# A change to a kernel

A Trainium2 kernel in raw Bass. Each change is traced through the code before it is run; then its result is given, and at the end why.

## The inputs

From the reference program:

~~~python
D_MODEL = 1024
BATCH = 1
SEQ = 256
DEPTH = 1
CHUNK = 64
Q_BLOCK = 128
SB_HEAD_DIM = 64
SB_HEADS = D_MODEL // 128
SB_WIDTH = SB_HEADS * SB_HEAD_DIM
SSM_WIDTH = D_MODEL // 2
SSM_GROUP = 16
SSM_GROUPS = SSM_WIDTH // SSM_GROUP
SSM_STATE = 64
N_MEM = 256
XA_HEADS = 4
XA_HEAD_DIM = D_MODEL // XA_HEADS
D_FF = 11 * D_MODEL // 4
CONV_WIDTH = 3
RMS_EPS = 1e-6
IN_WIDTH = 3 * SB_WIDTH + SSM_WIDTH + 2 * D_MODEL
DEPTH_2 = 2
GRID_W = 64
CTX_LEN = 256
N_MIXERS = 2
N_HEADS = 8
HEAD_DIM = D_MODEL // N_HEADS
N_GROUPS = 4
EXPERTS_PER_GROUP = 8
N_EXPERTS = N_GROUPS * EXPERTS_PER_GROUP
TOP_K = 2
D_EXPERT = D_MODEL // 2
MOE_BLOCK = 128
N_MOD = 6
EPS = 1e-6
_drawn_inputs = setup_inputs
def setup_inputs(seed=0):
    out = dict(first_inputs(seed))
    for name, value in second_inputs(seed + 1).items():
        if name != "x":
            out[name + "_2"] = value
    return out
def setup_inputs(seed=0):
    import zlib
    import numpy as np
    out = dict(_drawn_inputs(seed))
    spreads = {}
    factors = {'b_gate': 8.0,
     'ssm_a_re': 8.0,
     'ssm_b_re': 3.762,
     'ssm_b_im': 3.493,
     'ssm_c_re': 3.444,
     'ssm_c_im': 3.526,
     'ssm_b_glu': 8.0,
     'ffn_conv_b': 6.322,
     'ctx_2': 3.96,
     'c_ctx_2': 5.771,
     'ada_b_2': 2.747,
     'norm_mix_2': 3.159,
     'norm_ffn_2': 3.941,
     'onorm_a_2': 8.0}
    for name, (base, spread) in spreads.items():
        noise = np.random.default_rng([zlib.crc32(name.encode()), seed]).standard_normal(out[name].shape)
        drawn = base * np.exp(spread * noise) if base else spread * noise
        out[name] = jnp.asarray(drawn.astype(out[name].dtype))
    for name, factor in factors.items():
        out[name] = (out[name] * factor).astype(out[name].dtype)
    return out
~~~

## The kernel

This version passes the check below. Parts that the changes do not touch are left out, as marked.

~~~python
from contextlib import ExitStack
import concourse.bass as bass
from concourse import mybir
from concourse.alu_op_type import AluOpType as ALU
F32 = mybir.dt.float32
U32 = mybir.dt.uint32
I32 = mybir.dt.int32
ACT = mybir.ActivationFunctionType
AX = mybir.AxisListType
P = 128
T = 256
TT = T // P
D = 1024
KC = D // P
RING = 4
EXTRA = 4
SLOT = 4096
# ... lines 18 to 21 left out
SB_HEADS, SB_DIM = 8, 64
# ... lines 23 to 26 left out
D_FF = 2816
FC = D_FF // P
NH = 8
N_EXP, N_GRP, E_GRP = 32, 4, 8
D_EXP = 512
GRID_W = 64
# ... lines 33 to 40 stand in the diff
          "ex_added": "added", "ada_added": "added", "rt_full": "logits", "dg_full": "logits",
          "rn_x_squared": "x_squared_or_flipped", "dl_flipped": "x_squared_or_flipped",
# ... lines 43 to 60 left out
class Counter:
    def __init__(self, sem, step=1):
        self.sem, self.step, self.count, self.base = sem, step, 0, 0
    def tick(self):
        self.count += self.step
        return self.step
    def at(self, k):
        return self.base + self.step * k
class Kit:
    def __init__(self, nc, ctx, io):
        self.nc, self.ctx, self.io = nc, ctx, io
        self.counters, self.names = {}, {}
        self.tiles, self.issued, self.used = [], 0, 0
# ... lines 74 to 83 stand in the diff
        n = self.names[name] = self.names.get(name, 0) + 1
        return name if n == 1 else f"{name}_{n}"
    def sb(self, name, shape, dt=F32, ctx=None):
        return (ctx or self.ctx).enter_context(self.nc.sbuf_tensor(self.unique(name), shape, dt))
    def ps(self, name, shape, ctx, dt=F32):
        return ctx.enter_context(self.nc.psum_tensor(self.unique(name), shape, dt))
    def counter(self, name, step=1):
        name = SHARED.get(name, name)
        if name not in self.counters:
            self.counters[name] = Counter(self.ctx.enter_context(self.nc.semaphore(name)), step)
        return self.counters[name]
# ... lines 95 to 98 left out
    def queue(self, *parts, slot=None):
        g = len(self.tiles)
        if slot is None:
            slot = min(range(RING), key=lambda i: self.latest[i])
# ... lines 103 to 112 left out
    def no_extra_slots(self):
        self.ring[RING:] = [None] * EXTRA
    def issue(self, sp, done, until=None):
        while self.issued < (len(self.tiles) if until is None else until):
            g = self.issued
            slot, before = self.slot[g], self.before[g]
# ... lines 119 to 125 stand in the diff
                    dst = dst.rearrange("p (a n) -> p a n", a=shape[0])
                sp.dma_start(dst, src).then_inc(self.landed[slot], 16)
            self.issued += 1
    def tile(self, eng, g, a):
        slot = self.slot[g]
        eng.wait_ge(self.landed[slot], self.need[g])
        words = sum(s[0] * s[1] for _, s, _ in self.tiles[g])
        return self.ring[slot][:, 0:words].rearrange("p (a n) -> p a n", a=a)
# ... lines 134 to 137 left out
def queue_columns(K, w, n_total, n=512):
# ... lines 139 to 163 left out
def stage_setup(K):
# ... lines 165 to 168 left out
    K.cols, pieces, at = {}, [], 0
    for name, a in rows:
        K.cols[name] = at
# ... lines 172 to 176 left out
    K.params = K.sb("params", [P, n_tiles * P])
    K.ident = K.sb("ident", [P, P])
    K.ones = K.sb("ones", [P, P])
    K.incl = K.sb("incl", [P, 2, P])
    K.after = K.sb("after", [P, P])
    K.xT = K.sb("xT", [P, KC, T])
# ... lines 183 to 188 stand in the diff
    turned, moved = K.counter("rows_turned"), K.counter("rows_moved")
    squared, rooted, inverted, scaled, chunked = (K.counter(n) for n in (
        "norm_squared", "norm_rooted", "hn_inverted", "norm_scaled", "rt_rowed"))
    with K.stage() as st:
# ... lines 193 to 196 left out
        ps = K.ps("setup_ps", [P, 2, 512], st)
        n_ps = K.ps("setup_normed", [P, KC // 2, 2, T], st)
        gain = lambda c: K.col("norm_mix_pre", c)
# ... lines 200 to 211 left out
        def _(act):
# ... lines 213 to 222 left out
            act.activation(root[:, 0:TT], root[:, 0:TT], ACT.Sqrt, bias=K.epsb[:, :]).then_inc(rooted.sem, rooted.tick())
            act.wait_ge(inverted.sem, inverted.at(1))
            act.activation(n_rows[:, 1, :], x_rows[:, 1, :], ACT.Copy, scale=root[:, 1:2]).then_inc(scaled.sem, scaled.tick())
# ... lines 226 to 290 left out
    def __init__(self, K, rows, raw, dst, gain, shift=None):
        self.K, self.rows, self.raw, self.dst, self.gain, self.shift = K, rows, raw, dst, gain, shift
    def load(self, eng, dram):
        landed = self.K.counter("rows_landed", 16)
        eng.dma_start(self.rows, dram.rearrange("(a p) d -> p a d", p=P)).then_inc(landed.sem, landed.tick())
    def begin(self, st):
        K = self.K
        self.landed, self.turned, self.moved = K.counter("rows_landed", 16), K.counter("rows_turned"), K.counter("rows_moved")
        self.squared, self.summed, self.rooted, self.normed = (K.counter(n) for n in (
            "norm_squared", "norm_summed", "norm_rooted", "norm_scaled"))
        self.ps = K.ps("rows_ps", [P, 2, 512], st)
    def turn(self, pe):
        pe.wait_ge(self.landed.sem, self.landed.count)
        for q in range(TT * KC // 4):
            if q >= 2:
                pe.wait_ge(self.moved.sem, self.moved.at(q - 1))
            for j in range(4):
                a, c = divmod(4 * q + j, KC)
                mm = pe.transpose(self.ps[:, q % 2, j * P:(j + 1) * P], self.rows[:, a, c * P:(c + 1) * P], self.K.ident[:, :])
            mm.then_inc(self.turned.sem, self.turned.tick())
    def sum(self, pe):
        for c in range(KC):
            if c % 4 == 0:
                pe.wait_ge(self.squared.sem, self.squared.at(c // 4 + 1))
            mm = pe.matmul(self.ps[:, 0, 0:T], self.K.ones[:, :], self.dst[:, c, :], start=c == 0, stop=c == KC - 1)
        mm.then_inc(self.summed.sem, self.summed.tick())
# ... lines 317 to 335 left out
        K = self.K
        own = K.own["dve"]
# ... lines 338 to 344 left out
def stage_norm(K, src, dst, gain, shift=None, residual=None, post=None):
    nc = K.nc
    squared, summed, rooted, normed = (K.counter(n) for n in ("norm_squared", "norm_summed", "norm_rooted", "norm_scaled"))
    own = K.own["dve"]
# ... lines 349 to 388 left out
    def __init__(self, K, rooms, post, dst, pre, shift=None):
        self.K, self.post, self.dst, self.pre, self.shift = K, post, dst, pre, shift
        self.sq, self.g = rooms
    def begin(self, st):
        K = self.K
# ... lines 394 to 442 left out
        K = self.K
        ones, last = K.ones[:, :], KC - 1
# ... lines 445 to 485 left out
        own = self.K.own["dve"]
# ... lines 487 to 538 left out
def stage_linear_renorm(K, src, rn, mem=None, fill=None):
    nc = K.nc
    full, free = K.products, K.counter("linear_free")
    g0 = K.used
    with K.stage() as st:
        ps = K.ps("linear_ps", [P, KC // 2, 2, T], st)
# ... lines 545 to 548 left out
        at = lambda c: ps[:, c % 4, c // 4, :]
# ... lines 550 to 605 left out
    K.used = g0 + (4 if fill else 2)
def linear_stage(K, src, n_chunks, evac, kc=KC, per_tile=4, n=T, beside=None, token_major=()):
    nc = K.nc
    full, free = K.products, K.counter("linear_free")
    g0 = K.used
    tiles = -(-n_chunks // per_tile)
    banks = 4
    with K.stage() as st:
        ps = K.ps("linear_ps", [P, banks, 512], st)
# ... lines 615 to 619 left out
        def _(pe):
            q = 0
            for t in range(tiles):
# ... lines 623 to 626 left out
                for j in range(TT if tok else min(per_tile, n_chunks - t * per_tile)):
                    if q >= banks:
                        pe.wait_ge(free.sem, free.at(q - banks + 1))
# ... lines 630 to 640 left out
        def _(act):
            q = 0
            for t in range(tiles):
                if t in act_steps:
                    act_steps[t](act)
                for j in range(TT if t in token_major else min(per_tile, n_chunks - t * per_tile)):
# ... lines 647 to 649 left out
                    evac(act, t, j, ps[:, q % banks, 0:512 if t in token_major else n]).then_inc(free.sem, free.tick())
# ... lines 651 to 654 left out
    K.used = g0 + tiles
def stage_stick_breaking(K, qT, kT, v, oT):
    nc = K.nc
    W = T + P
    pairs = SB_HEADS // 2
    names = ("xa_scores", "sb_scaled", "sb_size", "sb_soft", "sb_masked", "sb_sums", "sb_arg", "sb_weights", "sb_causal", "xa_mixed", "xa_stored")
    scores, scaled, size, soft, masked, sums, arg, weights, causal, mixed, stored = (K.counter(x) for x in names)
    with K.stage() as st:
# ... lines 663 to 666 left out
        w = K.sb("sb_w", [P, 2, 2, W], ctx=st)
# ... lines 668 to 675 stand in the diff
        @block.tensor
        def _(pe):
# ... lines 678 to 693 left out
            def mix(i):
# ... lines 695 to 697 left out
                for h in range(2):
                    cols = slice(i * P + SB_DIM * h, i * P + SB_DIM * (h + 1))
                    o = o_ps[SB_DIM * h:SB_DIM * (h + 1), i % 2, :]
                    pe.matmul(o[:, 0:T], v[:, 0, cols], w[:, i % 2, h, 0:T], start=True, stop=False)
# ... lines 702 to 720 stand in the diff
            def softplus_part(i):
# ... lines 722 to 725 left out
                act.activation(zs[:, b], z_ps[:, :, 0:W], ACT.Copy, scale=SB_DIM ** -0.5).then_inc(scaled.sem, scaled.tick())
# ... lines 727 to 760 left out
        def _(dve):
# ... lines 762 to 783 left out
            for i in range(pairs):
                finish_arg(i)
# ... lines 786 to 792 stand in the diff
def exact_exp(K, dve, out, x, k, r, two_k):
    own = K.own["dve"]
# ... lines 795 to 815 left out
def ssm_params(K, S, st):
    io = K.io
    loads = K.counter("ssm_loads", 16)
    made, turned, moved, angle, waved = (K.counter(x) for x in ("ssm_made", "rows_turned", "rows_moved", "ssm_angle", "ssm_waved"))
# ... lines 820 to 829 left out
    ps = K.ps("ssm_ps", [P, 3, 512], st)
# ... lines 831 to 833 left out
    def first_turns(pe):
        pe.wait_ge(made.sem, made.at(1))
        pe.transpose(ps[:, 0, 0:ST], ldr[:, :], K.ident[0:ST, 0:ST]).then_inc(turned.sem, turned.tick())
# ... lines 837 to 849 left out
    turn = 6.283185
    def angles(act):
        act.wait_ge(made.sem, made.at(2))
        act.activation(v(CO), v(PC), ACT.Sin, scale=turn).then_inc(angle.sem, angle.tick())
        act.activation(v(SI), v(PH), ACT.Sin, scale=turn).then_inc(angle.sem, angle.tick())
# ... lines 855 to 860 left out
    def programs(block):
# ... lines 862 to 896 left out
        def _(dve):
# ... lines 898 to 968 left out
            for h in range(2):
# ... lines 970 to 972 left out
                ins = tt(bx[r, 1, :, h, :], bb[r, 1], br[r, 1], ALU.add)
                if h == 0:
                    ins.then_inc(own.sem, own.tick())
                    dve.wait_ge(own.sem, own.count)
            ins.then_inc(made.sem, made.tick())
# ... lines 978 to 980 left out
            for which, dst in enumerate((S["sin"], S["cos"])):
                for i in range(ST):
                    ins = ts(dst[:, i, :], tm[:, :], s[:, PH, i:i + 1], None, ALU.mult)
                ins.then_inc(own.sem, own.tick())
# ... lines 985 to 1000 left out
def stage_ssm_scan(K, S, uT, yT):
# ... lines 1002 to 1004 left out
    with K.stage() as st:
# ... lines 1006 to 1008 left out
        zz = K.hT[:, 0:4, :].rearrange("p (b j) t -> p b j t", b=2)
# ... lines 1010 to 1016 stand in the diff
        def _(pe):
# ... lines 1018 to 1029 left out
            for n in range(ADA_FRONT):
                ada_multiply(pe, n)
# ... lines 1032 to 1041 stand in the diff
                r = slice(32 * (i % 4), 32 * (i % 4) + 32)
                o = yp[r, (i // 4) % 2, 0:T]
                for n, (c, a, j) in enumerate(((0, 0, 0), (2, 1, 1), (1, 1, 0), (1, 0, 1))):
                    mm = pe.matmul(o, S["cT"][:, c, i // 4, r], pz[:, i % 2, a, j, :], start=n == 0, stop=n == 3,
                                   tile_position=(0, 32 * (i % 4)))
                mm.then_inc(y_full.sem, y_full.tick())
        @block.vector
        def _(dve):
# ... lines 1050 to 1063 left out
            for i in range(ST):
# ... lines 1065 to 1076 left out
                for j in range(2):
                    ins = dve.tensor_tensor_scan(out=zz[:, b, j, :], data0=rr[:, b, :], data1=z[:, b, j, :],
                                                 initial=0.0, op0=ALU.mult, op1=ALU.add)
                ins.then_inc(scanned.sem, scanned.tick())
# ... lines 1081 to 1095 left out
        def _(act):
            ada_conditions(K, None, act)
            for i in range(ST):
                if i >= 2:
# ... lines 1100 to 1106 stand in the diff
        @block.sync
        def _(sp):
            K.issue(sp, K.used)
def stage_glu(K, yT, oT):
    gated = K.counter("glu_gated")
    sig = K.sb("glu_sig", [P, 4, T], ctx=K.part)
    free = K.counter("linear_free")
    def evac(act, t, j, ps):
        return act.activation(sig[:, j, :], ps, ACT.Sigmoid, bias=K.col("ssm_b_glu", j))
    def programs(block):
        @block.vector
        def _(dve):
            for j in range(4):
# ... lines 1120 to 1126 stand in the diff
    with K.stage() as st:
        tmp = K.sb("merge_tmp", [P, 2, 2, T], ctx=st)
        ps = K.ps("merge_ps", [P, 4, 512], st)
        block = st.enter_context(nc.Block())
        @block.tensor
        def _(pe):
            wa = K.tile(pe, g0, 4)
            ws = K.tile(pe, g0 + 1, 4)
            for c in range(KC):
                if c >= 4:
                    pe.wait_ge(took.sem, took.at(c - 3))
                for j, (w, o) in enumerate(((wa, o_attn), (ws, o_ssm))):
                    for k in range(4):
                        mm = pe.matmul(ps[:, c % 4, j * T:(j + 1) * T], w[:, k, c * P:(c + 1) * P], o[:, k, :],
                                       start=k == 0, stop=k == 3)
                mm.then_inc(full.sem, full.tick())
            K.done_at[g0] = K.done_at[g0 + 1] = full.count
# ... lines 1144 to 1150 stand in the diff
                                          gates[:, c:c + KC + 1:KC, :], ALU.mult).then_inc(took.sem, took.tick())
                dve.wait_ge(took.sem, took.at(c + 1))
                dve.tensor_tensor(dst[:, c, :], tmp[:, c % 2, 0, :], tmp[:, c % 2, 1, :], ALU.add)
        @block.scalar
        def _(act):
            mem.load(act, K.io["mem"][0])
        @block.sync
        def _(sp):
            K.issue(sp, g0 + 2)
    K.used = g0 + 2
def stage_cross(K, mem, qT, kT, v, oT):
# ... lines 1162 to 1164 left out
    full, free = K.products, K.counter("linear_free")
    g0 = K.used
    tiles = D // 512
    scores, peak, probs, normed, turned, moved, mixed, stored = (K.counter(x) for x in (
        "xa_scores", "xa_peak", "xa_probs", "xa_normed", "rows_turned", "rows_moved", "xa_mixed", "xa_stored"))
    with K.stage() as st:
# ... lines 1171 to 1176 left out
        t_ps = K.ps("xa_t", [P, 2, TT, T], st)
# ... lines 1178 to 1180 left out
        def _(pe):
            def values(n):
                t, j = divmod(n, TT)
                w = K.tile(pe, g0 + t, KC)
                if n >= 2:
                    pe.wait_ge(free.sem, free.at(n - 1))
# ... lines 1187 to 1198 left out
            def turn(h):
                pe.wait_ge(normed.sem, normed.at(h + 1))
                if h >= 2:
                    pe.wait_ge(moved.sem, moved.at(h - 1))
                for a in range(TT):
                    for m in range(TT):
                        mm = pe.transpose(t_ps[:, h % 2, m, a * P:(a + 1) * P], p[:, h % 2, a, m * P:(m + 1) * P], K.ident[:, :])
                mm.then_inc(turned.sem, turned.tick())
# ... lines 1207 to 1233 left out
        def _(dve):
            own = K.own["dve"]
            def softmax(h):
# ... lines 1237 to 1243 left out
                for a in range(TT):
                    ins = dve.tensor_scalar(p[:, h % 2, a, :], p[:, h % 2, a, :], sm[:, h, a:a + 1], None, ALU.mult)
                ins.then_inc(normed.sem, normed.tick())
# ... lines 1247 to 1258 left out
        def _(act):
# ... lines 1260 to 1266 left out
            def move_values(n):
                t, j = divmod(n, TT)
                act.wait_ge(full.sem, full.at(n + 1))
                act.activation(v[:, j, t * 512:(t + 1) * 512], v_ps[:, n % 2, :], ACT.Copy).then_inc(free.sem, free.tick())
            def move_turned(h):
# ... lines 1272 to 1274 left out
                act.activation(pT[:, h % 2, :, :], t_ps[:, h % 2, :, :], ACT.Copy).then_inc(moved.sem, moved.tick())
# ... lines 1276 to 1281 left out
            move_turned(XA_HEADS - 1)
        @block.sync
# ... lines 1284 to 1293 stand in the diff
        block = st.enter_context(nc.Block())
# ... lines 1295 to 1301 stand in the diff
                    pe.wait_ge(conved.sem, conved.at(2 * (c - 3)))
                for j in range(2):
                    for k in range(KC):
                        mm = pe.matmul(ps[:, c % 4, j * T:(j + 1) * T], w[:, j * KC + k, (c % per) * P:(c % per + 1) * P],
# ... lines 1306 to 1309 left out
        def _(act):
            context.load(act, K.io["ctx_2"][0])
            for c in range(FC):
# ... lines 1313 to 1315 left out
                for j in range(2):
                    act.activation(cv[:, c % 2, j, :], ps[:, c % 4, j * T:(j + 1) * T], ACT.Identity,
                                           scale=K.col("ffn_conv_w2", j * FC + c), bias=K.col("ffn_conv_b", j * FC + c)).then_inc(base.sem, base.tick())
# ... lines 1319 to 1321 left out
        def _(dve):
            own = K.own["dve"]
            for c in range(FC):
                dve.wait_ge(base.sem, base.at(2 * c + 2))
                for lag in (1, 2):
                    for j in range(2):
                        out = cv[:, c % 2, j, lag:T]
                        ins = dve.scalar_tensor_tensor(out=out, in0=ps[:, c % 4, j * T:(j + 1) * T - lag],
                                                       scalar=K.col(f"ffn_conv_w{2 - lag}", j * FC + c), in1=out,
                                                       op0=ALU.mult, op1=ALU.add)
                        if lag == 1:
                            ins.then_inc(own.sem, own.tick())
# ... lines 1334 to 1339 stand in the diff
                pool.wait_ge(gelued.sem, gelued.at(c + 1))
# ... lines 1341 to 1365 stand in the diff
                    context.sum(pe)
                for c in range(KC):
# ... lines 1368 to 1376 stand in the diff
                    i, j = divmod(f - turned, per)
# ... lines 1378 to 1385 stand in the diff
        def _(act):
            rn.square_x(act)
# ... lines 1388 to 1393 stand in the diff
            rn.roots(act)
# ... lines 1395 to 1404 stand in the diff
            setup(pool)
            rn.on_pool(pool)
        @block.sync
        def _(sp):
            K.issue(sp, g0 + tiles)
    K.used = g0 + tiles
def copy_to(dst):
    return lambda act, t, j, ps: act.activation(dst[:, 4 * t + j, :], ps, ACT.Copy)
# ... lines 1413 to 1423 stand in the diff
    for n in ("xa_wk", "xa_wq", "xa_wv", "xa_wo"):
        queue_columns(K, io[n][0], D)
# ... lines 1426 to 1434 stand in the diff
        proj = K.sb("proj", [P, 32, T], ctx=K.part)
        yT = K.sb("ssm_y", [P, 4, T], ctx=K.part)
        v = proj[:, 8:12, :].rearrange("p (a b) t -> p a (b t)", a=TT)
        ada_setup(K)
        with ExitStack() as banks:
# ... lines 1440 to 1451 left out
                K.ada["ps"], K.ada["t_ps"] = K.ps("ada_ps", [P, 512], banks), K.ps("ada_t", [P, 512], banks)
                stage_ssm_scan(K, S, proj[:, 12:16, :], yT)
            o_ssm = K.sb("o_ssm", [P, 4, T], ctx=K.part)
            o_attn = K.sb("o_attn", [P, 4, T], ctx=K.part)
            stage_glu(K, yT, o_ssm)
            stage_stick_breaking(K, proj[:, 0:4, :], proj[:, 4:8, :], v, o_attn)
# ... lines 1458 to 1464 stand in the diff
        stage_cross(K, memT, qT, kT, values, K.hT)
        stage_linear_renorm(K, K.hT, Renorm(K, (qT, kT), gain("norm_xa_post"), K.hT, gain("norm_ffn_pre")))
def first_block_ffn(K, setup, context, room, dst, pre, shift):
# ... lines 1468 to 1475 stand in the diff
def ada_products(t):
    q, kind = divmod(t, 3)
# ... lines 1478 to 1480 left out
def queue_ada(K, g):
    l, t = divmod(g, ADA)
    q, kind = divmod(t, 3)
    w = lambda k, c, n: K.io["ada_w_2"][l, k * P:(k + 1) * P, c:c + n]
    if kind < 2:
# ... lines 1486 to 1517 stand in the diff
    c, parts = K.ada["c"], K.ada["parts"]
    if dve:
        dve.memset(c[:, :, :], 0.0).then_inc(cleared.sem, cleared.tick())
        dve.tensor_reduce(parts[:, :], K.ident[:, :].rearrange("p (j r) -> p r j", j=4), AX.X,
                          ALU.add).then_inc(cleared.sem, cleared.tick())
    if act:
# ... lines 1524 to 1547 stand in the diff
        "norm_squared", "norm_summed", "norm_rooted", "hn_spread", "norm_scaled", "hn_done"))
    inverted = K.counter("hn_inverted")
    with K.stage() as st:
        sq = K.sb("hn_sq", [P, 2, n], ctx=st)
        r = K.sb("hn_r", [NH, n], ctx=st)
        ps = K.ps("hn_ps", [P, 3, 512], st)
        block = st.enter_context(nc.Block())
        @block.scalar
        def _(act):
            for h in range(NH):
                if h >= 2:
                    act.wait_ge(summed.sem, summed.at(h - 1))
                act.activation(sq[:, h % 2, :], t[:, h, 0:n], ACT.Square, scale=eps_scale ** 0.5).then_inc(squared.sem, squared.tick())
            act.wait_ge(summed.sem, summed.at(NH if eps is None else NH + 1))
            act.activation(r[:, :], ps[0:NH, 0, 0:n], ACT.Sqrt,
                           bias=K.epsb[0:NH, :] if eps is None else 0.0).then_inc(rooted.sem, rooted.tick())
        @block.tensor
        def _(pe):
            for h in range(NH):
                pe.wait_ge(squared.sem, squared.at(h + 1))
                pe.matmul(ps[0:NH, 0, 0:n], S["head_sum"][:, h, :], sq[:, h % 2, :], start=h == 0,
                          stop=eps is None and h == NH - 1,
                          skip_group_check=eps is not None).then_inc(summed.sem, summed.tick())
            if eps is not None:
                for t in range(n // P):
                    mm = pe.matmul(ps[0:NH, 0, t * P:(t + 1) * P], eps[:, t, :], K.ident[:, :], start=False, stop=True,
                                   skip_group_check=True)
                mm.then_inc(summed.sem, summed.tick())
            pe.wait_ge(inverted.sem, inverted.at(1))
            for h in range(NH):
                if h >= 2:
                    pe.wait_ge(scaled.sem, scaled.at(h - 1))
                pe.matmul(ps[:, 1 + h % 2, 0:n], K.ident[0:NH, h:h + 1].broadcast_to([NH, P]), r[:, :], start=True, stop=True).then_inc(spread.sem, spread.tick())
        @block.vector
        def _(dve):
            dve.wait_ge(rooted.sem, rooted.at(1))
# ... lines 1584 to 1611 left out
        own = K.own["pool"]
# ... lines 1613 to 1622 left out
BLK = 32
def front_schedule():
    yield "gates", 0, None
    first = [("solve", 0, j) for j in range(BLK - 1)]
# ... lines 1627 to 1684 left out
        own = K.own["dve"]
# ... lines 1686 to 1727 left out
    full = K.products
    g0 = K.used
# ... lines 1730 to 1740 left out
        ps = K.ps("dl_front", [P, 6, 512], st)
# ... lines 1742 to 1750 left out
        at = lambda d, h: 16 * d + 4 * (h % HG)
# ... lines 1752 to 1769 left out
                    mm.then_inc(dg["full"].sem, dg["full"].tick())
# ... lines 1771 to 1821 left out
                    mm.then_inc(dl["turned"].sem, dl["turned"].tick())
# ... lines 1823 to 1852 left out
                    act.wait_ge(dg["full"].sem, dg["full"].at(1))
                    for d in range(2):
                        act.activation(S["beta"][:, d], logits[:, 0, d], ACT.Sigmoid).then_inc(dg["took"].sem, dg["took"].tick())
                    act.wait_ge(dg["added"].sem, dg["added"].at(1))
# ... lines 1857 to 1902 left out
                    act.wait_ge(dl["turned"].sem, dl["turned"].at(h + 1))
# ... lines 1904 to 1921 left out
                    ins.then_inc(dg["added"].sem, dg["added"].tick())
# ... lines 1923 to 1985 left out
    K.used = g0 + 8
# ... lines 1987 to 2034 left out
        ps = K.ps("dl_ps", [P, 6, 512], st)
# ... lines 2036 to 2048 left out
        at = lambda d, h: 16 * d + 4 * (h % HG)
# ... lines 2050 to 2115 left out
                    mm.then_inc(dl["turned"].sem, dl["turned"].tick())
# ... lines 2117 to 2182 left out
                    act.wait_ge(dl["turned"].sem, dl["turned"].at(h + 1))
# ... lines 2184 to 2236 left out
    made, conved, free = K.counter("gc_made"), K.counter("conv_done"), K.counter("linear_free")
# ... lines 2238 to 2266 left out
    added, squared, scaled, weighed, full, sized, rooted, inverted, biased, moved_bias, rowed, shifted = (K.counter(x) for x in (
        "ada_added", "norm_squared", "norm_scaled", "rt_weighed", "rt_full", "norm_summed", "norm_rooted", "hn_inverted",
        "rt_biased", "rt_bias_moved", "rt_rowed", "rt_shifted"))
    tops, size, exps, chosen, counted, made = (K.counter(x) for x in (
        "rt_tops", "rt_size", "rt_exps", "rt_chosen", "rt_counted", "rt_made"))
    turned, moved = K.counter("rows_turned"), K.counter("rows_moved")
# ... lines 2273 to 2275 left out
        gain = lambda k: gains[:, k:k + 1]
# ... lines 2277 to 2288 left out
        sel = K.sb("rt_sel", [P, TT, 8], ctx=st)
# ... lines 2290 to 2295 left out
        t_ps = K.ps("rt_turn", [P, 4, 512], st)
# ... lines 2297 to 2451 left out
    own = K.own["dve"]
# ... lines 2453 to 2456 left out
    def step(ins):
        ins.then_inc(own.sem, own.tick())
# ... lines 2459 to 2467 left out
    step(dve.tensor_tensor_scan(out=start, data0=ones, data1=cap, initial=0.0, op0=ALU.mult, op1=ALU.add))
    step(dve.tensor_scalar(R["any_left"][:, :], sel[:, 0:1], float(SLOTS), None, ALU.is_gt))
    step(dve.scalar_tensor_tensor(out=where[:, :, 2, :], in0=left, scalar=4.0 * T, in1=place, op0=ALU.mult, op1=ALU.add))
# ... lines 2471 to 2486 left out
    step(dve.tensor_reduce(R["at"][:, :, :], where[:, :, 0:2, :], AX.X, ALU.add))
# ... lines 2488 to 2518 left out
def routing(K, part):
    R = {n: K.sb("route_" + n, [P, TT, N_EXP + 2], ctx=part) for n in ("place", "weight", "left")}
# ... lines 2521 to 2523 left out
    R["at"] = K.sb("route_at", [P, TT, 2], ctx=part)
# ... lines 2525 to 2531 left out
    fc, H, pairs = D_EXP // P, SLOTS, N_EXP // 2
    full = K.products
# ... lines 2534 to 2537 left out
     given_turned, back_moved, y0_moved, y1_moved, added) = (K.counter(x if x.startswith("rows") else "ex_" + x) for x in names)
    g0 = K.used
    UP1, UP3, Y0, Y1 = 1, 2, 3, 4
    tiles = 2 * T // P
    jobs = lambda p: (1, 2) if p == 0 else (p + 2,) if p + 2 <= tiles else ()
    step = lambda p, n: full.base + 4 * p + n + (2 if p else min(n, 2))
# ... lines 2544 to 2555 left out
        hid = K.sb("ex_hid", [P, 512], ctx=st)
# ... lines 2557 to 2927 left out
def second_block(K):
# ... lines 2929 to 2960 left out
    with ExitStack() as part:
        R = routing(K, part)
# ... lines 2963 to 2967 left out
    with ExitStack() as part:
        R = routing(K, part)
# ... lines 2970 to 3000 left out
def kernel(**inputs):
# ... lines 3002 to 3006 left out
    for name in INPUTS:
        a = np.ascontiguousarray(inputs[name])
        arrays[f"in_{name}"] = a
        io[name] = nc.dram_tensor(f"in_{name}", a.shape, mybir.dt.from_np(a.dtype), kind="ExternalInput").ap()
# ... lines 3011 to 3014 left out
~~~

## The check

Each version is built for the chip and then run in the instruction-level simulator with its race detector on. The run must end, and the outputs must be finite and agree with the reference within bounds. A version can fail by a data race, a semaphore race, a deadlock, NaN or inf, wrong values, a read of memory that it has not written, or a refusal by the build. The simulator fills memory that was never written with NaN and refuses most reads of bytes that still belong to an earlier tile.

## Change 1, to the kernel above

~~~diff
--- before.py
+++ after.py
@@ -33,8 +33,10 @@
 SLOTS = 64
 LAST = 2 * T - SLOTS
 ADA = 12
-ADA_SCAN = 18
 ADA_FRONT = 3
+SWEEP = 1024
+SWEEPS = 6 * D * KC // SWEEP
+SWEPT_UP = D_FF // P
 SHARED = {"dl_squared": "squared", "norm_squared": "squared", "dl_sized": "summed", "norm_summed": "summed",
           "dl_scaled": "scaled", "norm_scaled": "scaled", "merge_took": "taken", "down_taken": "taken", "dg_took": "taken",
           "rt_made": "made", "gc_made": "made", "ex_made": "made", "ex_silued": "activated", "ffn_gelued": "activated",
@@ -74,10 +76,10 @@
         self.slots = RING + EXTRA
         self.landed = [ctx.enter_context(nc.semaphore(f"slot{i}_landed")) for i in range(self.slots)]
         self.queued, self.latest = [0] * self.slots, [-1] * self.slots
-        self.slot, self.before, self.first_expert_tile = [], [], {}
+        self.slot, self.before, self.first_expert_tile, self.sweep_tiles = [], [], {}, []
         self.need = []
         self.products = self.counter("products")
-        self.done_at = {}
+        self.done_at, self.swept_at = {}, {}
         self.own = {n: Counter(ctx.enter_context(nc.semaphore(f"{n}_own_step"))) for n in ("dve", "act", "pool")}
         self.ring = [self.sb(f"ring{i}", [P, SLOT]) for i in range(RING)] + [None] * EXTRA
     def unique(self, name):
@@ -119,7 +121,10 @@
             if before >= done or self.ring[slot] is None:
                 break
             if before >= 0:
-                sp.wait_ge(self.products.sem, self.done_at[before])
+                if before in self.swept_at:
+                    sp.wait_ge(self.counter("ada_swept").sem, self.swept_at[before])
+                else:
+                    sp.wait_ge(self.products.sem, self.done_at[before])
             for off, shape, src in self.tiles[g]:
                 dst = self.ring[slot][:, off:off + shape[0] * shape[1]]
                 if len(src.shape) == 3:
@@ -183,6 +188,7 @@
     K.hT = K.sb("hT", [P, KC, T])
     K.rstd = K.sb("rstd", [P, T])
     K.epsb = K.sb("epsb", [P, 1])
+    K.cond = K.sb("cond", [P, KC])
     K.mods = [K.sb(f"mods{l}", [P, 2, 6 * KC]) for l in range(2)]
     K.gains = [K.sb(f"gains{l}", [P, 2, 2, KC]) for l in range(2)]
     loads, x_loads, made = K.counter("setup_loads", 16), K.counter("setup_x", 16), K.counter("setup_made")
@@ -668,8 +674,6 @@
         z_ps = K.ps("sb_z", [P, 2, 512], st)
         r_ps = K.ps("sb_r", [P, 2, 512], st)
         o_ps = K.ps("sb_o", [P, 2, 512], st)
-        ada_tiles = 2 * ADA - ADA_SCAN
-        ada_multiply, ada_turn, ada_move = ada_beside(K, ADA_SCAN, ada_tiles)
         block = st.enter_context(nc.Block())
         def causal_parts(t, b):
             return t[:, b, :, 0:P], t[:, b, :, T:W]
@@ -702,19 +706,12 @@
                     mm = pe.matmul(o[:, P:T], v[:, 1, cols], w[:, i % 2, h, T:W], start=False, stop=True)
                 mm.then_inc(mixed.sem, mixed.tick())
             make_scores(0)
-            ada_multiply(pe, 0)
             make_scores(1)
-            ada_multiply(pe, 1)
             for i in range(pairs):
                 sum_later(i)
                 if i + 2 < pairs:
                     make_scores(i + 2)
-                if i + 2 < ada_tiles:
-                    ada_multiply(pe, i + 2)
                 mix(i)
-            for n in range(pairs + 2, ada_tiles):
-                ada_multiply(pe, n)
-            ada_turn(pe, 1)
         @block.scalar
         def _(act):
             own = K.own["act"]
@@ -786,7 +783,6 @@
                 if 1 <= i < pairs - 1:
                     softplus(i + 1)
                 store(i)
-            ada_move(dve, 1, lambda out, x: dve.tensor_copy(out, x))
         @block.sync
         def _(sp):
             K.issue(sp, K.used)
@@ -1010,7 +1006,7 @@
         rr = K.hT[:, 4:6, :]
         bu = K.ps("ssm_bu", [P, 4, 512], st)
         yp = K.ps("ssm_yp", [P, 2, 512], st)
-        ada_multiply, ada_turn, ada_move = ada_beside(K, 0, ADA_SCAN)
+        ada_multiply, ada_turn, ada_move = ada_beside(K)
         silued, cleared = K.counter("ada_silued"), K.counter("ada_cleared")
         block = st.enter_context(nc.Block())
         @block.tensor
@@ -1032,10 +1028,10 @@
             for i in range(ST):
                 if i + 2 < ST:
                     make_drive(i + 2)
-                if i + ADA_FRONT < ADA_SCAN:
+                if i + ADA_FRONT < ADA:
                     ada_multiply(pe, i + ADA_FRONT)
                 if i + ADA_FRONT == ADA + 1:
-                    ada_turn(pe, 0)
+                    ada_turn(pe)
                 pe.wait_ge(back.sem, back.at(i + 1))
                 if i % 4 == 0 and i >= 8:
                     pe.wait_ge(y_skip.sem, y_skip.at(i // 4 - 1))
@@ -1100,7 +1096,7 @@
                     act.wait_ge(scanned.sem, scanned.at(i - 1))
                 act.activation(rr[:, i % 2, :], S["cos"][:, i, :], ACT.Identity, scale=0.0, bias=S["r"][:, i:i + 1]).then_inc(spread.sem, spread.tick())
                 if i + ADA_FRONT == ADA:
-                    ada_move(act, 0, lambda out, x: act.activation(out, x, ACT.Copy))
+                    ada_move(act)
             for c in range(4):
                 act.wait_ge(y_skip.sem, y_skip.at(c + 1))
                 act.activation(yT[:, c, :], yT[:, c, :], ACT.Gelu_apprx_tanh).then_inc(y_out.sem, y_out.tick())
@@ -1120,7 +1116,7 @@
                 dve.wait_ge(free.sem, free.at(j + 1))
                 dve.tensor_tensor(oT[:, j, :], yT[:, j, :], sig[:, j, :], ALU.mult).then_inc(gated.sem, gated.tick())
     linear_stage(K, yT, 4, evac, kc=4, beside=lambda st: ({}, {}, programs))
-def stage_merge(K, o_attn, o_ssm, gates, dst, mem, finish):
+def stage_merge(K, o_attn, o_ssm, gates, dst, mem):
     nc = K.nc
     full, took = K.products, K.counter("merge_took")
     g0 = K.used
@@ -1144,7 +1140,8 @@
         @block.vector
         def _(dve):
             own = K.own["dve"]
-            finish(dve)
+            added = K.counter("ada_added")
+            ada_finish(K, 0, K.ada["t_ps"], added, added.at(0))(dve)
             for c in range(KC):
                 dve.wait_ge(full.sem, full.at(c + 1))
                 dve.tensor_tensor(tmp[:, c % 2, :, :], ps[:, c % 4, :].rearrange("p (j t) -> p j t", j=2),
@@ -1284,10 +1281,12 @@
         def _(sp):
             K.issue(sp, g0 + tiles)
     K.used = g0 + tiles
-def stage_ffn_up(K, src, hid, context):
+def stage_ffn_up(K, src, hid, context, sweep):
     nc = K.nc
     full, base, conved, gelued, made = K.products, K.counter("conv_base"), K.counter("conv_done"), K.counter("ffn_gelued"), K.counter("ffn_made")
     g0, per = K.used, 2
+    of = [g for g in range(g0, len(K.tiles)) if g not in K.sweep_tiles]
+    tiles = of[FC // per] - g0
     with K.stage() as st:
         cv = K.sb("ffn_cv", [P, 2, 2, T], ctx=st)
         ps = K.ps("ffn_ps", [P, 4, 512], st)
@@ -1295,7 +1294,7 @@
         @block.tensor
         def _(pe):
             for c in range(FC):
-                g = g0 + c // per
+                g = of[c // per]
                 if c % per == 0:
                     w = K.tile(pe, g, 2 * KC)
                 if c >= 4:
@@ -1334,6 +1333,7 @@
                             dve.wait_ge(own.sem, own.count)
                         else:
                             ins.then_inc(conved.sem, conved.tick())
+                sweep.step(dve, c)
         @block.gpsimd
         def _(pool):
             for c in range(FC):
@@ -1341,25 +1341,28 @@
                 pool.tensor_tensor(hid[:, c, :], cv[:, c % 2, 0, :], cv[:, c % 2, 1, :], ALU.mult).then_inc(made.sem, made.tick())
         @block.sync
         def _(sp):
-            K.issue(sp, g0 + FC // per)
-    K.used = g0 + FC // per
-def stage_ffn_down(K, hid, rn, setup, context):
+            K.issue(sp, K.sweep_tiles[SWEPT_UP // 4])
+    K.used = g0 + tiles
+def stage_ffn_down(K, hid, rn, setup, context, sweep):
     nc = K.nc
     full = K.products
     g0, per = K.used, 4
-    tiles = -(-FC // per)
+    of = [g for g in range(g0, len(K.tiles)) if g not in K.sweep_tiles]
+    tiles = of[-(-FC // per)] - g0
     turned = 4 * per
     with K.stage() as st:
         ps = K.ps("down_ps", [P, KC // 2, 2, T], st)
         rn.begin(st)
         context.begin(st)
+        sweep.room(st)
         block = st.enter_context(nc.Block())
         at = lambda c: ps[:, c % 4, c // 4, :]
+        row_ps, turned_ps = context.ps[:, 0, :], context.ps[:, 1, 0:2 * 4 * ADA]
         @block.tensor
         def _(pe):
             for f in range(turned):
                 if f % per == 0:
-                    w = K.tile(pe, g0 + f // per, per)
+                    w = K.tile(pe, of[f // per], per)
                 if f == 2:
                     context.turn(pe)
                 if f == 8:
@@ -1368,9 +1371,14 @@
                     mm = pe.matmul(at(c), w[:, f % per, c * P:(c + 1) * P], hid[:, f, :],
                                    start=f == 0 and c < 4, stop=False, skip_group_check=True)
                 mm.then_inc(full.sem, full.tick())
-                K.done_at[g0 + f // per] = full.count
-            last = [K.tile(pe, g0 + t, min(per, FC - t * per)) for t in range(turned // per, tiles)]
+                K.done_at[of[f // per]] = full.count
+            pe.wait_ge(context.rooted.sem, context.rooted.at(1))
+            sweep.sum(pe, row_ps)
+            down = -(-FC // per)
+            last = [K.tile(pe, of[t], min(per, FC - t * per)) for t in range(turned // per, down)]
             for c in range(KC):
+                if c == 2:
+                    sweep.turn(pe, turned_ps)
                 if c >= 4:
                     pe.wait_ge(rn.copied.sem, rn.copied.at(c - 3))
                 for f in range(turned, FC):
@@ -1378,8 +1386,8 @@
                     mm = pe.matmul(at(c), last[i][:, j, c * P:(c + 1) * P], hid[:, f, :], start=False,
                                    stop=f == FC - 1 and c >= 4, skip_group_check=True)
                 mm.then_inc(full.sem, full.tick())
-            for t in range(turned // per, tiles):
-                K.done_at[g0 + t] = full.count
+            for t in range(turned // per, down):
+                K.done_at[of[t]] = full.count
             rn.sum_lengths(pe, ps)
             rn.add_up(pe, ps)
         @block.scalar
@@ -1388,6 +1396,7 @@
             context.square(act)
             context.root(act)
             context.shift_rows(act)
+            sweep.move(act, row_ps)
             for c in range(KC):
                 act.wait_ge(full.sem, full.at(turned + c + 1))
                 rn.evict(act, c, at(c))
@@ -1395,10 +1404,19 @@
             rn.renew(act, ps)
         @block.vector
         def _(dve):
+            sweep.prepare(dve)
+            for q in range(SWEPT_UP, SWEPT_UP + 4):
+                sweep.step(dve, q)
             context.move_rows(dve)
+            for q in range(SWEPT_UP + 4, SWEPT_UP + 14):
+                sweep.step(dve, q)
             context.scale(dve)
+            for q in range(SWEPT_UP + 14, SWEEPS):
+                sweep.step(dve, q)
             for c in range(KC):
                 rn.cross_lengths(dve, c)
+                if c == 3:
+                    sweep.finish(dve, turned_ps)
             rn.invert(dve)
         @block.gpsimd
         def _(pool):
@@ -1413,11 +1431,9 @@
 def queue_first_block(K):
     io = K.io
     queue_columns(K, io["w_in"][0], 4096)
-    for g in range(ADA_SCAN):
+    for g in range(ADA):
         queue_ada(K, g)
     queue_columns(K, io["ssm_w_glu"][0], 512)
-    for g in range(ADA_SCAN, 2 * ADA):
-        queue_ada(K, g)
     for n in ("w_branch_attn", "w_branch_ssm"):
         K.queue((0, (4, D), rows_of(io[n][0], 0, D)))
     queue_columns(K, io["w_out"][0], D)
@@ -1426,9 +1442,13 @@
     for c in range(0, FC, 2):
         K.queue((0, (KC, 2 * P), rows_of(io["ffn_w_up"][0], c * P, 2 * P)),
                 (2 * P * KC, (KC, 2 * P), rows_of(io["ffn_w_up"][0], D_FF + c * P, 2 * P)))
+        if c % 4 == 0:
+            queue_sweep(K, c // 4)
     for f in range(0, FC, 4):
         n = min(4, FC - f)
         K.queue((0, (n, D), io["ffn_w_down"][0][f * P:(f + n) * P].rearrange("(k p) n -> p k n", p=P)))
+        for t in range(6 + f // 2, min(8 + f // 2, ADA)):
+            queue_sweep(K, t)
 def first_block(K):
     gain = lambda name: (lambda c: K.col(name, c))
     with ExitStack() as K.part:
@@ -1458,7 +1478,7 @@
             memT, turned_mem, kT, qT = (K.sb(n, [P, KC, T], ctx=K.part) for n in ("memT", "mem_turned", "xa_kT", "xa_qT"))
             values = K.sb("xa_v", [P, TT, D], ctx=K.part)
             mem = Rows(K, values[:, :, :], turned_mem, memT, gain("norm_mem"))
-            stage_merge(K, o_attn, o_ssm, proj[:, 16:32, :], K.hT, mem, ada_finish(K))
+            stage_merge(K, o_attn, o_ssm, proj[:, 16:32, :], K.hT, mem)
         rn = Renorm(K, (proj[:, 0:KC, :], proj[:, KC:2 * KC, :]), gain("norm_mix_post"), K.hT, gain("norm_xa_pre"))
         stage_linear_renorm(K, K.hT, rn, mem=mem, fill=(memT, copy_to(kT)))
         linear_stage(K, K.hT, KC, copy_to(qT))
@@ -1468,8 +1488,9 @@
     gain = lambda name: (lambda c: K.col(name, c))
     with ExitStack() as K.part:
         hid = K.sb("ffn_hid", [P, FC, T], ctx=K.part)
-        stage_ffn_up(K, K.hT, hid, context)
-        stage_ffn_down(K, hid, Renorm(K, (K.hT, room), gain("norm_ffn_post"), dst, pre, shift=shift), setup, context)
+        sweep = Sweep(K, K.part)
+        stage_ffn_up(K, K.hT, hid, context, sweep)
+        stage_ffn_down(K, hid, Renorm(K, (K.hT, room), gain("norm_ffn_post"), dst, pre, shift=shift), setup, context, sweep)
 def ada_setup(K):
     K.ada = {"row": K.sb("ada_row", [P, 512], ctx=K.part), "c": K.sb("ada_c", [P, KC, 62], ctx=K.part),
              "parts": K.sb("ada_parts", [P, 32], ctx=K.part)}
@@ -1486,32 +1507,29 @@
         K.queue((0, (1, SLOT), w(2 * q + kind, 0, SLOT)))
     else:
         K.queue(*((2048 * h, (1, 2048), w(2 * q + h, SLOT, 2048)) for h in range(2)))
-def ada_beside(K, first, n):
+def ada_beside(K):
     full, free = K.products, K.counter("ada_free")
     row, c, parts, ps, t_ps = (K.ada[x] for x in ("row", "c", "parts", "ps", "t_ps"))
-    tiles = t_ps[:, 0:2 * 4 * 2 * ADA].rearrange("p (i j r) -> p i j r", j=4, r=2)
+    tiles = t_ps[:, 0:4 * 2 * ADA].rearrange("p (i j r) -> p i j r", j=4, r=2)
     g0 = K.used
-    K.used = g0 + n
-    def multiply(pe, i):
-        l, t = divmod(first + i, ADA)
-        g = g0 + i
+    K.used = g0 + ADA
+    def multiply(pe, t):
+        g = g0 + t
         pe.wait_ge(K.landed[K.slot[g]], K.need[g])
         w = K.ring[K.slot[g]]
-        if l and t == 0:
-            pe.wait_ge(free.sem, free.at(1))
         for m, (k, j, at) in enumerate(ada_products(t)):
             part = j % 4
             mm = pe.matmul(ps[32 * part:32 * part + 32, :], c[:, k, 30 - 2 * j:62 - 2 * j], w[:, at:at + 512],
                            start=t == 0 and m < 4, stop=t == ADA - 1 and m >= 4, tile_position=(0, 32 * part), skip_group_check=True)
         mm.then_inc(full.sem, full.tick())
         K.done_at[g] = full.count
-    def turn(pe, l):
+    def turn(pe):
         pe.wait_ge(free.sem, free.at(1))
         for j in range(4):
-            pe.matmul(tiles[:, ADA * l:ADA * (l + 1), j, :], row[:, j * P:(j + 1) * P], parts[:, 0:2 * ADA], start=True, stop=True)
-    def move(eng, l, copy):
-        eng.wait_ge(full.sem, K.done_at[g0 + ADA * (l + 1) - 1 - first])
-        copy(row[:, :], ps[:, :]).then_inc(free.sem, free.tick())
+            pe.matmul(tiles[:, :, j, :], row[:, j * P:(j + 1) * P], parts[:, 0:2 * ADA], start=True, stop=True)
+    def move(act):
+        act.wait_ge(full.sem, K.done_at[g0 + ADA - 1])
+        act.activation(row[:, :], ps[:, :], ACT.Copy).then_inc(free.sem, free.tick())
     return multiply, turn, move
 def ada_conditions(K, dve, act):
     silued, cleared = K.counter("ada_silued"), K.counter("ada_cleared")
@@ -1524,24 +1542,77 @@
         act.wait_ge(cleared.sem, cleared.at(1))
         for v, name in enumerate(("c", "c_ctx")):
             act.activation(c[:, :, 30 + v], K.params[:, K.cols[name]:K.cols[name] + KC], ACT.Silu).then_inc(silued.sem, silued.tick())
-def ada_finish(K):
-    added = K.counter("ada_added")
-    t_ps = K.ada["t_ps"]
+        act.activation(K.cond[:, :], K.params[:, K.cols["c"]:K.cols["c"] + KC], ACT.Silu)
+def ada_finish(K, l, t_ps, added, first):
     def finish(dve):
-        for l in range(2):
-            b0 = K.cols[f"ada_b{l}"]
-            for v in range(2):
-                at = 2 * 4 * ADA * l + v
-                dve.tensor_tensor(K.mods[l][:, v, :], t_ps[:, at:at + 2 * 4 * ADA - 1:2], K.params[:, b0:b0 + 6 * KC],
-                                  ALU.add).then_inc(added.sem, added.tick())
-        dve.wait_ge(added.sem, added.at(4))
-        for l in range(2):
-            for v in range(2):
-                for i, (name, scale) in enumerate(((f"norm_mix{l}", 1), (f"norm_ffn{l}", 4))):
-                    g = K.cols[name]
-                    dve.scalar_tensor_tensor(out=K.gains[l][:, v, i, :], in0=K.mods[l][:, v, scale * KC:(scale + 1) * KC],
-                                             scalar=1.0, in1=K.params[:, g:g + KC], op0=ALU.add, op1=ALU.mult)
+        b0 = K.cols[f"ada_b{l}"]
+        for v in range(2 - l):
+            dve.tensor_tensor(K.mods[l][:, v, :], t_ps[:, v:v + 2 * 4 * ADA - 1:2], K.params[:, b0:b0 + 6 * KC],
+                              ALU.add).then_inc(added.sem, added.tick())
+        dve.wait_ge(added.sem, first + 2 - l)
+        for v in range(2 - l):
+            for i, (name, scale) in enumerate(((f"norm_mix{l}", 1), (f"norm_ffn{l}", 4))):
+                g = K.cols[name]
+                dve.scalar_tensor_tensor(out=K.gains[l][:, v, i, :], in0=K.mods[l][:, v, scale * KC:(scale + 1) * KC],
+                                         scalar=1.0, in1=K.params[:, g:g + KC], op0=ALU.add, op1=ALU.mult)
     return finish
+def queue_sweep(K, t):
+    queue_ada(K, ADA + t)
+    K.sweep_tiles.append(len(K.tiles) - 1)
+class Sweep:
+    def __init__(self, K, ctx):
+        self.K = K
+        self.swept, self.summed, self.rowed, self.turned, self.added = (K.counter("ada_" + n) for n in (
+            "swept", "summed", "rowed", "turned", "added"))
+        self.acc = K.sb("ada_acc", [P, 6 * D], ctx=ctx)
+        for n, g in enumerate(K.sweep_tiles):
+            K.swept_at[g] = 4 * n + 4
+    def room(self, st):
+        self.row = self.K.sb("ada_row1", [P, 512], ctx=st)
+        self.sel = self.K.sb("ada_sel", [P, 62], ctx=st)
+        self.parts = self.K.sb("ada_parts1", [P, 32], ctx=st)
+    def step(self, dve, q):
+        K = self.K
+        t, m = divmod(q, 4)
+        g = K.sweep_tiles[t]
+        if m == 0:
+            dve.wait_ge(K.landed[K.slot[g]], K.need[g])
+        w = K.ring[K.slot[g]][:, SWEEP * m:SWEEP * (m + 1)]
+        k, to = (2 * (t // 3) + t % 3, SWEEP * m) if t % 3 < 2 else (2 * (t // 3) + m // 2, SLOT + SWEEP * (m % 2))
+        acc = self.acc[:, to:to + SWEEP]
+        if k == 0:
+            ins = dve.tensor_scalar(acc, w, K.cond[:, k:k + 1], None, ALU.mult)
+        else:
+            dve.wait_ge(self.swept.sem, q)
+            ins = dve.scalar_tensor_tensor(out=acc, in0=w, scalar=K.cond[:, k:k + 1], in1=acc, op0=ALU.mult, op1=ALU.add)
+        ins.then_inc(self.swept.sem, self.swept.tick())
+    def prepare(self, dve):
+        own = self.K.own["dve"]
+        dve.memset(self.sel[:, :], 0.0).then_inc(own.sem, own.tick())
+        dve.wait_ge(own.sem, own.count)
+        dve.memset(self.sel[:, 30:31], 1.0).then_inc(self.added.sem, self.added.tick())
+        dve.tensor_reduce(self.parts[:, :], self.K.ident[:, :].rearrange("p (j r) -> p r j", j=4), AX.X,
+                          ALU.add).then_inc(self.added.sem, self.added.tick())
+    def sum(self, pe, ps):
+        pe.wait_ge(self.swept.sem, SWEEPS)
+        pe.wait_ge(self.added.sem, self.added.at(2))
+        for j in range(ADA):
+            part = j % 4
+            mm = pe.matmul(ps[32 * part:32 * part + 32, :], self.sel[:, 30 - 2 * j:62 - 2 * j], self.acc[:, 512 * j:512 * j + 512],
+                           start=j < 4, stop=j >= 8, tile_position=(0, 32 * part), skip_group_check=True)
+        mm.then_inc(self.summed.sem, self.summed.tick())
+    def move(self, act, ps):
+        act.wait_ge(self.summed.sem, self.summed.at(1))
+        act.activation(self.row[:, :], ps, ACT.Copy).then_inc(self.rowed.sem, self.rowed.tick())
+    def turn(self, pe, t_ps):
+        pe.wait_ge(self.rowed.sem, self.rowed.at(1))
+        tiles = t_ps.rearrange("p (i j r) -> p i j r", j=4, r=2)
+        for j in range(4):
+            mm = pe.matmul(tiles[:, :, j, :], self.row[:, j * P:(j + 1) * P], self.parts[:, 0:2 * ADA], start=True, stop=True)
+        mm.then_inc(self.turned.sem, self.turned.tick())
+    def finish(self, dve, t_ps):
+        dve.wait_ge(self.turned.sem, self.turned.at(1))
+        ada_finish(self.K, 1, t_ps, self.added, self.added.at(2))(dve)
 def stage_head_norm(K, S, t, n, scale, eps_scale=1.0, gain=None, times=None, refill=False, eps=None):
     nc = K.nc
     squared, summed, rooted, spread, scaled, done = (K.counter(x) for x in (
~~~

### Trace

1. Hunks in order.
 - Constants: ADA_SCAN goes; SWEEP = 1024, SWEEPS = 48, SWEPT_UP = 22 arrive.
 - Kit: `sweep_tiles`, `swept_at`; `issue` waits on `ada_swept` for a slot last held by a sweep tile. `K.cond` [P, 8] in SBUF.
 - Stick-breaking and ssm scan: the layer-1 ada matmuls, turn and move go; layer 0 stays.
 - Merge: `ada_finish` for l = 0 only.
 - ffn_up: tile indices go through `of`; DVE `sweep.step`; new issue bound.
 - ffn_down: `of`; sweep sum, move, turn and finish on both banks of `context.ps`.
 - Queue order: sweep tiles lie among up and down tiles.
 - `Sweep`: `ada_acc` [P, 6144], row, sel, parts, and counters swept, summed, rowed, turned, added.

2. Scan stage. PE multiplies t = 0..2 up front, then `ada_multiply(pe, i + 3)` while i + 3 < 12, so t = 11 comes at i = 8. The scalar engine moves at i = 9 on `K.done_at[g0 + ADA - 1]`, set earlier in the build by the PE program. PE turns at i = 10 after `free.at(1)`. These are the points layer 0 used before. `K.used = g0 + ADA` matches the queue, where `ssm_w_glu` now follows 12 ada tiles. In stick-breaking the multiplies, the turn and the DVE move all go together, so no wait is left without its increment.

3. `K.cond`: who writes it? `act.activation(K.cond[:, :], ... ACT.Silu)` sits under `if act:`, which the scan calls. It carries no increment, and DVE first reads it in ffn_up, several blocks later. The merge output `dst[:, c, :]` also crosses blocks with no increment, but how a block ends is not printed. What the printed code does show is later scalar-engine increments (glu's `free`) that DVE waits for, and the scalar queue is strict FIFO by the Trainium skill's PSUM page. That closes it.

4. Sweep arithmetic. Queue for l = 1: kinds 0 and 1 load row block 2q + kind, columns 0..4095; kind 2 loads columns 4096..6143 of blocks 2q and 2q + 1.
 - q = 0: t = 0, m = 0, k = 0, to = 0, `tensor_scalar` writes.
 - q = 4: t = 1, k = 1, accumulates at 0.
 - q = 8, 9: t = 2, k = 0, to = 4096 and 5120, first writes; q = 10, 11 accumulate k = 1 there.
 - q = 47: t = 11, m = 3, k = 6 + 1 = 7, to = 5120.

 Every column is written before it is accumulated, and each accumulate waits `swept >= q`, which only all q earlier steps can satisfy. This covers the stale same-engine read that the Trainium skill's VectorE page warns of. Both SBUF inputs start at partition 0, so the quadrant hang does not arise.

5. Ring order, counted from ffn_up's g0: u0 s0 u1 u2 s1 u3 u4 s2 u5 u6 s3 u7 u8 s4 u9 u10 s5 = 0..16, then d0 17, s6 18, s7 19, d1 20, s8 21, s9 22, d2 23, s10 24, s11 25, d3 26, d4 27, d5 28. `min(range(RING), key=latest)` rotates, so the predecessor is g - 4.

6. Can ffn_up deadlock? Its bound is s5 = 16.
 - Tile 5 (u3, needed at c = 6) waits swept 4, reached after DVE c = 3.
 - Tile 8 (u5, c = 10) waits swept 8, after c = 7.
 - Tile 11 (u7, c = 14) waits swept 12, after c = 11; tile 14 (u9, c = 18) waits 16, after c = 15.
 - s5, needed by step 20, follows u8, finished at c = 17.
 - Tile 17 waits swept 20, after c = 19; tile 19 waits u10, at c = 21. Tile 20 has predecessor 16, so `before >= done` breaks.

 DVE makes 22 steps, leaving half of s5 in its slot, untouched. `K.used` moves by of[11] - g0 = 17. No cycle.

7. Can ffn_down? DVE: steps 22..25, move_rows, 26..35, scale, 36..47.
 - d1 waits swept 24: step 23, before move_rows. PE turns rows at f = 2 with d0 already there.
 - s8 (step 32) waits d0, finished at f = 3. d2 (f = 8) waits swept 32: step 31, before scale.
 - scale needs PE's `context.sum` at f = 8, which needs d2, available without scale.
 - s10 waits d1 (f = 7); s11 waits swept 36: step 35. d3 (f = 12) waits 40: step 39, after scale, which f = 8 alone feeds.
 - d4 waits d2; d5 waits 44. `sweep.sum` waits 48 before d4 and d5 are used; neither gates any step.

 The schedule is tight but acyclic. `of[6]` needs a tile queued after d5; that queueing is left out, so nothing is concluded from it.

8. Added semaphore, shared with `ex_added`. Merge ticks twice and waits at(0) + 2. In ffn_down, could `self.added.at(2)` be met by those old ticks? Names such as `rows_turned` are reused with at(1) in many stages, so `base` must advance per stage, though the lines of `stage` are left out. Base is then 2: `prepare` brings 4, which `sum` awaits; finish waits at(2) + 1 = 5, met by its single v = 0 tick. `prepare` also separates the two memsets of `sel` with `own`.

9. PSUM bank 0 of `context.ps`: `context.sum` writes it and the scalar engine's root reads it; PE then waits `context.rooted.at(1)` before overwriting. Swept 48 also places scale before it. Bank 1 held transposes; `context.sum` waits for squares of moved rows, so the copies are over before `sweep.turn`. The scalar engine reads bank 0 after `summed`, PE writes bank 1 after `rowed`, DVE reads after `turned`. Each handover has a semaphore on the producing instruction.

10. Matmul shapes: `sel[:, 30 - 2j:62 - 2j]` puts the one at column 2j. Four column tiles start at j < 4, each in its own quadrant, and accumulate through j = 11. All 32 rows are written, zeros included, so `row` holds no garbage. `parts[:, 0:24]` folds the quadrants; tiles [12, 2] with stride 8 land at 8i + 2j + r, and 0:95:2 takes 48 columns. That is layer 0's layout.

11. Tail: the scalar engine's `sweep.move` precedes its evictions; PE turns before c = 2; DVE finishes after c = 3. PE's c >= 4 waits on `copied`, while the turn comes earlier, so finish cannot block its own producer.

12. `mods[1][:, 1]` and `gains[1][:, 1]` are no longer written. Their readers, if any, are in left-out lines of the second block; the printed lines show none. SBUF grows by 24 KiB of acc plus about 2.4 KiB inside the ffn part; the total cannot be formed.

13. Weighing: ring order, semaphore counts, banks and arithmetic hold in the printed lines. The riskiest new access is `sweep.sum` overwriting the bank that `context.sum` used, closed by `pe.wait_ge(context.rooted.sem, context.rooted.at(1))`. The open doubts are the unwritten context modulation of layer 1 and space. The forecast is a pass.

Verdict before the run: it passes the check (chance of passing: 82 in 100).

### Result

The version passed the check. It also gave the right result on a Trainium2 chip.

## Why change 1 passed

A near version deadlocked:

~~~text
DeadlockException: Deadlock detected!
simulate(): machine quiescent with 5 timeline(s) still parked — deadlock:
  Core 0: PL waits for SP, SP waits for DVE, DVE waits for PL.
  The program has branches, so an instruction said to be still to come may never run.
  Core 0: PL is stuck at I-3782 (EventSemaphore, just before kernel.py:1676): barrier_Pool_Activation_PE_DVE_SP_gather (Sem96) is 3 and must be >= 4. SP I-3779 (Drain, just before kernel.py:132) would add 1, but comes 2 instructions after I-3767, where SP is stuck; 60 more instructions would add to it.
[cut]
~~~

From that version to this one:

~~~diff
--- before.py
+++ after.py
@@ -1342,5 +1342,5 @@
         @block.sync
         def _(sp):
-            K.issue(sp, g0 + tiles)
+            K.issue(sp, K.sweep_tiles[SWEPT_UP // 4])
     K.used = g0 + tiles
 def stage_ffn_down(K, hid, rn, setup, context, sweep):
~~~

The riskiest place is what SP may issue before the `stage_ffn_up` block ends. Counted from g0, s5 is tile 16 and d0 is tile 17. DVE makes 22 sweep steps there (`FC` = 22, one per c), so `ada_swept` stops at 22 and s5 is half used.

Tile 20 (d1) follows tile 16 in its slot, and its wait is `swept_at` = 4·5 + 4 = 24. The passing line `K.issue(sp, K.sweep_tiles[SWEPT_UP // 4])` passes `done` = 16, so `if before >= done` breaks before that wait.

The near version's `g0 + tiles` is 17. 16 is below 17, so SP waits for 24. Steps 22 and 23 come only in the next block's DVE program, which DVE cannot reach until the barrier gathers SP.

The message fits: Sem96 is 3 of 4, the missing add is SP's `Drain`, and SP is stuck at I-3767. The printed part does not name the semaphore that SP waits on, but it says that SP waits for DVE. Of the two kinds of wait in `issue`, `products` is ticked by PE in the printed programs and `ada_swept` by DVE, so the wait is the one on `ada_swept`. The `Drain` stands 2 instructions later, room for tile 20's single DMA before tile 21 (predecessor 17) breaks.

The deciding rule comes from the code and the message: SP must not wait, before a block's barrier, for steps placed after it.

The trace in hindsight. Step 6 decided it: "DVE makes 22 steps, leaving half of s5 in its slot" and "Tile 20 has predecessor 16, so `before >= done` breaks". Recounted, tile order, predecessors and sweep counts in steps 5 to 7 hold. 

Step 8 guessed that `base` advances per stage, and step 3 left the end of a block open. The message now shows a `Drain` and a gathering barrier there; the pass fits the guess about `base`. Steps 7 and 12 rested on left-out lines: the pass settles that the build finds `of[6]`, that SBUF has room, and that no unwritten layer-1 context modulation harms the result.

To carry over. When work that frees ring slots is split across two blocks, count how far it gets in the first block, and check that the issuing queue's bound stops before any wait that needs a later step.
